# A change to a kernel

A Trainium2 kernel in raw Bass. Each change is traced through the code before it is run; then its result is given, and at the end why.

## The inputs

From the reference program:

~~~python
D_MODEL = 1024
BATCH = 1
SEQ = 256
DEPTH = 1
HEAD_DIM = 64
ATT_WIDTH = D_MODEL // 2
RWKV_WIDTH = D_MODEL - ATT_WIDTH
ATT_HEADS = ATT_WIDTH // HEAD_DIM
RWKV_HEADS = RWKV_WIDTH // HEAD_DIM
MIX_WIDTH = ATT_WIDTH + RWKV_WIDTH
DILATED_PATTERNS = ((128, 1), (512, 4), (2048, 16))
DECAY_LORA = 64
AAA_LORA = 64
GATE_LORA = 128
SHIFT_WIDTH = 3 * RWKV_WIDTH + DECAY_LORA + AAA_LORA + GATE_LORA
IN_WIDTH = 3 * ATT_WIDTH + SHIFT_WIDTH
PEER_N_KEYS = 128
PEER_N_EXPERTS = PEER_N_KEYS * PEER_N_KEYS
PEER_HEADS = 8
PEER_KEY_DIM = 256
PEER_TOPK = 16
PEER_TOKEN_BLOCK = 128
NORM_EPS = 1e-6
LNX_EPS = 64e-5
MASK_VALUE = -1e30
DEPTH_2 = 2
ROPE_THETA = 10000.0
GM_HEADS = D_MODEL // 2 // HEAD_DIM
GM_CHUNK = 128
NSA_HEADS = D_MODEL // 2 // HEAD_DIM
NSA_KV = NSA_HEADS // 4
NSA_HPG = NSA_HEADS // NSA_KV
CMP_LEN = 32
CMP_STRIDE = 16
SEL_BLOCK = 64
SEL_TOPN = 8
WINDOW = 512
Q_BLOCK = 128
POOL_WIDTH = D_MODEL // 2
POOL_WINDOWS = (2, 4, 8, 16)
S5_GROUP_CH = 16
def setup_inputs(seed=0):
    out = dict(first_inputs(seed))
    for name, value in second_inputs(seed + 1).items():
        if name != "x":
            out[name + "_2"] = value
    return out
def setup_inputs(seed=0):
    import zlib
    import numpy as np
    out = dict(_drawn_inputs(seed))
    spreads = {}
    factors = {'norm1_g': 2.911,
     'q_norm_g': 8.0,
     'k_norm_g': 8.0,
     'w_decay_up': 5.082,
     'k_k': 3.239,
     'lnx_g': 5.521,
     'lnx_b': 31.437,
     'norm2_g': 7.29}
    for name, (base, spread) in spreads.items():
        noise = np.random.default_rng([zlib.crc32(name.encode()), seed]).standard_normal(out[name].shape)
        drawn = base * np.exp(spread * noise) if base else spread * noise
        out[name] = __import__('jax').numpy.asarray(drawn.astype(out[name].dtype))
    for name, factor in factors.items():
        out[name] = (out[name] * factor).astype(out[name].dtype)
    return out
~~~

## The kernel

This version passes the check below. Parts that the changes do not touch are left out, as marked.

~~~python
from contextlib import ExitStack, contextmanager
import numpy as np
# ... lines 3 to 8 stand in the diff
AXX = mybir.AxisListType.X
P = 128
S = 256
TT = S // P
D = 1024
KT = D // P
# ... lines 15 to 20 stand in the diff
TOPK = 16
SLOTS = NH * TOPK
NEG = -1e30
NC_CMP = (S - 32) // 16 + 1
S5T = 16
NORM_EPS = 1e-6
T_ADA, T_IN_TOK, T_IN, T_OUT, T_QUERY = 48, 4, 22, 8, 16
T_FFN = 3 * FJ
T_EV_TOK, T_EV, T_GLU = 7, 12, 4
TOTAL = (T_ADA + T_IN_TOK + T_IN + T_OUT + T_QUERY + 4 * T_FFN + T_EV_TOK + T_EV + T_OUT + KT + T_GLU + KT)
# ... lines 31 to 66 left out
        self.now = 0
# ... lines 68 to 70 left out
    def one(self):
        self.now += 1
        return 1
def over_tiles(eng, first, count, body):
    turns = count // RING if count >= 2 * RING else 0
# ... lines 76 to 81 left out
def build(nc, A):
    with ExitStack() as ctx:
        def sb(name, shape, dt=F32, where=ctx):
            return where.enter_context(nc.sbuf_tensor(name, shape, dt))
        def sem(name):
            return ctx.enter_context(nc.semaphore(name))
# ... lines 88 to 93 stand in the diff
        vecs = sb("vecs", [P, NVEC])
        mats = sb("mats", [P, len(MATS), P])
        mod = sb("mod", [P, 48])
# ... lines 97 to 102 stand in the diff
        stored = sem("stored")
        tables = counter()
        sets = [[sem(f"stage{j}_{i}") for i in range(14)] for j in range(2)]
        stages = [0]
        stream = [0]
        def vec(name, i=0):
            return vecs[:, VEC[name][0] + i:VEC[name][0] + i + 1]
        def vec_all(name):
            return vecs[:, VEC[name][0]:VEC[name][1]]
        def mat(name):
            return mats[:, MAT[name], :]
        @contextmanager
        def stage():
# ... lines 116 to 121 left out
                    def _(pool):
                        pool.sem_clear(range(other[0].num, other[0].num + len(other)))
                yield block, mine
        def take(count):
            stream[0] += count
# ... lines 127 to 133 stand in the diff
        with stage() as (block, _):
            @block.sync
            def _(sp):
                for i in range(RING):
                    sp.dma_start(ring[:, i, :], A["stream"][i]).then_inc(loaded[i], 16)
            @block.scalar
            def _(act):
                act.dma_start(vecs[:, :], A["vecs"]).then_inc(consts_in, 16)
# ... lines 142 to 149 stand in the diff
                refill(sp, first, T_ADA)
# ... lines 151 to 185 stand in the diff
                @block.vector
                def _(dve):
                    n = counter()
                    dve.wait_ge(summed, 1)
                    nc.vector.tensor_scalar(rstd[:, :], ps[:, 0, 0:S], 1.0 / D, NORM_EPS, ALU.mult,
                                            ALU.add).then_inc(scaled, 1)
                    dve.wait_ge(root, 1)
                    nc.vector.reciprocal(rstd[:, :], rstd[:, :]).then_inc(v, 1)
# ... lines 194 to 278 stand in the diff
                    down(1, 7)
                    with pe.Fori(0, FJ // 2 - 2) as g:
# ... lines 281 to 283 left out
                        down(3, 13, g)
# ... lines 285 to 323 stand in the diff
            with ExitStack() as tmp, stage() as (block, (scored, shifted, maxed, exped, probs_ready, turned, turned_back,
# ... lines 325 to 328 left out
                done = [u for u in range(U) if u == U - 1 or units[u + 1]["j"] != units[u]["j"]]
# ... lines 330 to 396 left out
                                nc.vector.tensor_tensor(stat[:, g, 4:6], stat[:, g, 4:6], units[g]["gate"],
                                                        ALU.mult).then_inc(v, 1)
# ... lines 399 to 430 left out
        zT = sb("zT", [P, T_IN, S], where=mixer)
        vtok = sb("vtok", [P, TT, 512], where=mixer)
# ... lines 433 to 501 left out
        alpha, beta, kappa, rho = (sb(n, [P, 2, 4, S], where=wkv) for n in ("alpha", "beta", "kappa", "rho"))
# ... lines 503 to 509 left out
        logw = sb("logw", [P, 2, 4, S], where=feat)
# ... lines 511 to 513 left out
        with stage() as (block, (ups_in, squashed, raised, sig_done, v, kk_scaled, summed, *_)):
            @block.sync
            def _(sp):
                sp.dma_start(lora[:, :, :], A["lora_up"]).then_inc(ups_in, 16)
                sp.dma_start(g_up[:, :], A["g_up"]).then_inc(ups_in, 16)
# ... lines 519 to 542 left out
            def _(dve):
# ... lines 544 to 548 left out
                dve.wait_ge(sig_done, 16)
                nc.vector.tensor_scalar(logw[:, :, :, :].rearrange("p d a t -> p (d a t)"),
                                        logw[:, :, :, :].rearrange("p d a t -> p (d a t)"),
# ... lines 552 to 562 stand in the diff
                    nc.tensor.matmul(ps[:, b, :], mat("blockones"), sq[:, 2 * b:2 * b + 2, :].rearrange(flat),
                                     start=True, stop=True).then_inc(summed, 1)
                for j in range(4):
                    nc.tensor.matmul(ps[:, 2 + j // 2, j % 2 * S:j % 2 * S + S], g_up[:, j * P:(j + 1) * P],
                                     zT[:, 21, :], start=True, stop=True).then_inc(gated, 1)
# ... lines 568 to 588 left out
            def _(dve):
                n = counter()
                for b in range(2):
                    dve.wait_ge(summed, b + 1)
                    nc.vector.tensor_scalar(inv[:, 2 * b:2 * b + 2, :].rearrange(flat), ps[:, b, :], 1e-12, None,
                                            ALU.max).then_inc(kk_ready, 1)
                for d in range(2):
# ... lines 596 to 607 stand in the diff
                    nc.vector.tensor_tensor(off[:, d], pair[0], pair[1], ALU.subtract).then_inc(exp_in, 1)
                    dve.wait_ge(exp_in, d + 1)
                    nc.vector.tensor_tensor(carry[:, d, :], cum[:, d, :, P - 1:P].rearrange("p a b -> p (a b)"),
                                            off[:, d, :, P:P + 1].rearrange("p a b -> p (a b)"),
                                            ALU.subtract if d == 0 else ALU.add).then_inc(carry_in, 1)
# ... lines 613 to 633 left out
                for d in range(2):
# ... lines 635 to 645 left out
                    nc.vector.tensor_tensor(alpha[:, d], alpha[:, d], kk[:, :, :], ALU.mult).then_inc(v, n.one())
                    nc.vector.tensor_tensor(rho[:, d], rho[:, d], rT, ALU.mult).then_inc(v, n.one())
                dve.wait_ge(bonus_sum, 2)
                for b in range(2):
                    nc.vector.tensor_tensor(bonus[:, 2 * b:2 * b + 2, :].rearrange(flat), ps[:, 4 + b, :],
# ... lines 651 to 657 stand in the diff
            jobs += [(bk_tok[:, d, i, :], (beta, kappa)[i][:, d], d) for d in range(2) for i in range(2)]
# ... lines 659 to 666 left out
            def _(dve):
                for n, (dst, _, _) in enumerate(jobs):
                    if n % 2 == 0:
                        dve.wait_ge(turned, n + 1)
                        nc.vector.tensor_copy(dst, ps[:, n, :])
            @block.scalar
            def _(act):
                for n, (dst, _, _) in enumerate(jobs):
                    if n % 2:
# ... lines 676 to 685 stand in the diff
        def banks(b):
# ... lines 687 to 691 left out
        for first_chunk in (True, False):
            for d in range(2):
                c = d if first_chunk else 1 - d
                cols = slice(c * P, c * P + P)
                with stage() as (block, (products, masked, y_used, x_ready, xt_ready, level_in, g_ready, v, sa_ready,
# ... lines 697 to 714 stand in the diff
                                    last = nc.tensor.matmul(ps[:, bank + h // 4, h % 4 * P:h % 4 * P + P],
                                                            left[:, h, :], right[:, h, :], start=True, stop=True)
                                last.then_inc(counted, 1)
# ... lines 718 to 836 left out
            def _(act):
                act.wait_ge(centred, 1)
                nc.scalar.activation(ysq, y, ACT.Square).then_inc(squared, 1)
                act.wait_ge(root_in, 1)
                nc.scalar.activation(st[:, 1, :], st[:, 1, :], ACT.Sqrt).then_inc(root, 1)
# ... lines 842 to 895 left out
                def _(sp):
                    sp.dma_start(subkeys[:, :, :], A["subkeys"]).then_inc(keys_in, 16)
# ... lines 898 to 928 left out
        at = sb("at", [P, TT, 2, NH, TOPK], U32, where=pick)
# ... lines 930 to 969 left out
            def _(pool):
                nc.gpsimd.iota(digits[:, :], [[1, TOPK]], base=0, channel_multiplier=0,
                               allow_small_or_imprecise_dtypes=True).then_inc(counted, 1)
            @block.scalar
            def _(act):
                act.wait_ge(exp_in, 1)
                nc.scalar.activation(gates[:, :, :], gates[:, :, :], ACT.Exp).then_inc(exped, 1)
# ... lines 977 to 1019 left out
        TURNS = SLOTS // (2 * BATCH)
# ... lines 1021 to 1058 left out
                def _(act):
                    for t in range(TT):
                        act.wait_ge(logits, t + 1)
                        nc.scalar.activation(weights[:, t, :], weights[:, t, :], ACT.Gelu).then_inc(gelued, 1)
# ... lines 1063 to 1095 left out
        with stage() as (block, (turned, *_)):
# ... lines 1097 to 1104 left out
            def _(dve):
                for k in range(KT):
                    dve.wait_ge(turned, k + 1)
                    nc.vector.scalar_tensor_tensor(xT[:, k, :], ps[:, k, 0:S], mod[:, 40 + k:41 + k], xT[:, k, :],
                                                   ALU.mult, ALU.add)
# ... lines 1110 to 1117 stand in the diff
        et = sb("et", [P, TT, T_EV_TOK * P], where=even)
# ... lines 1119 to 1130 left out
            def _(sp):
                sp.dma_start(ws[:, :, :], A["gm_w"]).then_inc(tables_in, 16)
                sp.dma_start(gb[:, :, :], A["gm_b"]).then_inc(tables_in, 16)
# ... lines 1134 to 1284 left out
        for j in range(4):
            for g in range(2):
                h, r = j + 4 * g, slice(g * HD, (g + 1) * HD)
                base = dict(po=g * HD, j=4 + j, q=ez[r, 4 + j, :])
                units.append(dict(base, n=NC_CMP, k=kcmp[r, :], bias=cmp_mask[:, :, :], v=[vcmp[:, r]],
                                  gate=cmp_gate[:, :, h]))
                for b, keys_at, v_at in ((1, 10, 512), (2, 11, 640)):
                    units.append(dict(base, n=S, k=ez[r, keys_at, :], bias=causal[:, :, :],
                                      v=[et[:, t, v_at + g * HD:v_at + (g + 1) * HD] for t in range(TT)],
                                      gate=gl[:, :, h, b]))
        attention(units, mix, "nsa")
# ... lines 1296 to 1309 stand in the diff
            sums_a = sb("sums_a", [P, 4, S], where=tmp)
            sums_b = sb("sums_b", [P, 4, S], where=tmp)
            @block.sync
            def _(sp):
                sp.dma_start(pw[:, :, :], A["pool_w"].rearrange("g c d -> c g d")).then_inc(pool_in, 16)
                sp.dma_start(inv_count[:, :, :], A["inv_count"]).then_inc(pool_in, 16)
# ... lines 1316 to 1339 left out
            def _(pe):
                pe.wait_ge(pooled, 1)
                for g in range(4):
                    nc.tensor.matmul(ps[:, g, 0:S], pw[:, g, :], sums_a[:, g, :], start=True, stop=True
                                     ).then_inc(mapped, 1)
# ... lines 1345 to 1357 left out
            def _(sp):
                sp.dma_start(s5_b[:, :, :, :], A["s5_b"]).then_inc(b_in, 16)
                sp.dma_start(s5_c[:, :, :, :], A["s5_c"]).then_inc(b_in, 16)
# ... lines 1361 to 1371 left out
                def step(ins):
                    ins.then_inc(v, n.one())
                    dve.wait_ge(v, n.now)
# ... lines 1375 to 1503 left out
        with stage() as (block, (skipped, gelued, *_)):
            @block.vector
            def _(dve):
                for j in range(4):
                    nc.vector.scalar_tensor_tensor(oz[:, 4 + j, :], oz[:, 4 + j, :], vec("s5_d", j), ps[:, 2 + j, 0:S],
                                                   ALU.mult, ALU.add).then_inc(skipped, 1)
            @block.scalar
            def _(act):
# ... lines 1512 to 1518 stand in the diff
            def _(sp):
                refill(sp, first, T_GLU)
# ... lines 1521 to 1551 stand in the diff
            @block.sync
            def _(sp):
                sp.dma_start(A["out"].rearrange("(k p) t -> p k t", p=P), hT[:, :, :]).then_inc(stored, 16)
                sp.wait_ge(stored, 16)
def tiles_of(w, order=None):
    k, n = w.shape
    t = w.reshape(k // P, P, n // P, P).transpose(2, 1, 0, 3).reshape(n // P, P, -1)
# ... lines 1559 to 1565 stand in the diff
        g, u = tiles_of(f["ffn_w_gate_2"][layer, which]), tiles_of(f["ffn_w_up_2"][layer, which])
# ... lines 1567 to 1627 left out
    end = np.arange(NC_CMP) * 16 + 31
# ... lines 1629 to 1632 left out
    inv = np.float32(10000.0) ** (-np.arange(half, dtype=np.float32) / half)
# ... lines 1634 to 1649 left out
~~~

## The check

Each version is built for the chip and then run in the instruction-level simulator with its race detector on. The run must end, and the outputs must be finite and agree with the reference within bounds. A version can fail by a data race, a semaphore race, a deadlock, NaN or inf, wrong values, a read of memory that it has not written, or a refusal by the build. The simulator fills memory that was never written with NaN and refuses most reads of bytes that still belong to an earlier tile. The race detector takes semaphore waits and drains, with what follows from them, as order. Queue order serves between TensorE's matmuls and transposes, except in the row-tile case below; on another engine it does not order a compute instruction's write after an earlier compute instruction's read, whatever the distance. It also counts as data races, when nothing orders them, two engines on one PSUM bank and 32-partition quadrant, reads included; two matmuls from different row tiles of one tiling mode into one bank and quadrant; and two Pool instructions in which different Q7 cores both read or both write the same 16 partitions, the cores being counted from each operand's start partition. A wait on an engine's compute instruction covers its earlier compute instructions. Most reads of SBUF or PSUM bytes last written under another tensor's name are refused, padding included.

## Change 1, to the kernel above

~~~diff
--- before.py
+++ after.py
@@ -3,6 +3,7 @@
 import concourse.bass as bass
 from concourse import mybir
 F32 = mybir.dt.float32
+F32R = mybir.dt.float32r
 U32 = mybir.dt.uint32
 ACT = mybir.ActivationFunctionType
 ALU = mybir.AluOpType
@@ -15,6 +16,8 @@
 HD = 64
 NH = 8
 RING = 6
+PAIRS = 3
+AHEAD = 2
 FFN = 2816
 FJ = FFN // P
 NE = 128
@@ -88,6 +91,8 @@
         ring = sb("ring", [P, RING, D])
         xT = sb("xT", [P, KT, S])
         hT = sb("hT", [P, KT, S])
+        srch, srcl = sb("srch", [P, KT, S], F32R), sb("srcl", [P, KT, S], F32R)
+        wh, wl = sb("wh", [P, PAIRS, D], F32R), sb("wl", [P, PAIRS, D], F32R)
         mix = sb("mix", [P, KT, S])
         sq = sb("sq", [P, KT, S])
         rstd = sb("rstd", [P, S])
@@ -97,6 +102,8 @@
         gs = sb("gs", [P, 2, KT])
         ps = ctx.enter_context(nc.psum_tensor("ps", [P, 8, 512], F32))
         loaded = [sem(f"tile_loaded{i}") for i in range(RING)]
+        high_done = sem("high_done")
+        tiles_freed = sem("tiles_freed")
         tiles_used = sem("tiles_used")
         consts_in = sem("consts_in")
         table_in = sem("table_in")
@@ -127,7 +134,7 @@
             return stream[0] - count
         def refill(sp, first, count):
             def load(i, slot, turn):
-                sp.wait_ge(tiles_used, i + (first + 1))
+                sp.wait_ge(tiles_freed, i + (first + 1))
                 sp.dma_start(ring[:, slot, :], A["stream"][bass.ds(i + (first + RING), 1)]
                              .rearrange("a p n -> (a p) n")).then_inc(loaded[slot], 16)
             over_tiles(sp, first, min(count, TOTAL - RING - first), load)
@@ -142,8 +149,38 @@
                 act.dma_start(xT[:, :, :], A["xT"].rearrange("(k p) t -> p k t", p=P)).then_inc(consts_in, 16)
                 act.dma_start(mats[:, :, :], A["mats"].rearrange("m p n -> p m n")).then_inc(consts_in, 16)
                 act.wait_ge(consts_in, 48)
-        with ExitStack() as tmp, stage() as (block, (c_ready, *_)):
+        def high(act, tile, turns=0):
+            n = tile - T_ADA
+            act.wait_ge(loaded[tile % RING], turns * 16 + 16 * (tile // RING + 1))
+            if n >= PAIRS:
+                act.wait_ge(tiles_used, turns * RING + (n - PAIRS + 1))
+            nc.scalar.activation(wh[:, n % PAIRS, :], ring[:, tile % RING, :], ACT.Copy).then_inc(high_done, 1)
+        def low(dve, tile, turns=0):
+            n = tile - T_ADA
+            dve.wait_ge(high_done, turns * RING + (n + 1))
+            nc.vector.tensor_tensor(wl[:, n % PAIRS, :], ring[:, tile % RING, :],
+                                    wh[:, n % PAIRS, :].bitcast(F32), ALU.subtract).then_inc(tiles_freed, 1)
+        def product(out, tile, k, source, start, stop, turns=0, weights_move=False, src=None):
+            n = (tile - T_ADA) % PAIRS
+            w = wh[:, n, k * P:(k + 1) * P], wl[:, n, k * P:(k + 1) * P]
+            for p, (a, b) in enumerate(((0, 0), (0, 1), (1, 0))):
+                left, right = (source[b], w[a]) if weights_move else (w[a], source[b])
+                last = nc.tensor.matmul(out, left, right, start=(start and p == 0), stop=(stop and p == 2),
+                                        skip_group_check=True)
+            return last
+        def split_high(act, src, gain, done):
+            for k in range(KT):
+                nc.scalar.activation(srch[:, k, :], src[:, k, :], ACT.Copy, scale=gain(k) if gain else 1.0
+                                     ).then_inc(done, 1)
+        def split_low(dve, src, gain, high_part, done):
+            for k in range(KT):
+                dve.wait_ge(high_part, k + 1)
+                nc.vector.scalar_tensor_tensor(srcl[:, k, :], src[:, k, :], gain(k) if gain else 1.0,
+                                               srch[:, k, :].bitcast(F32), ALU.mult, ALU.subtract).then_inc(done, 1)
+        CHUNKS = 6 * D // D
+        with ExitStack() as tmp, stage() as (block, (c_ready, columns, v, *_)):
             cs = sb("cs", [P, KT], where=tmp)
+            acc = sb("acc", [P, CHUNKS, D], where=tmp)
             first = take(T_ADA)
             @block.sync
             def _(sp):
@@ -151,35 +188,50 @@
             @block.scalar
             def _(act):
                 nc.scalar.activation(cs[:, :], vec_all("c"), ACT.Silu).then_inc(c_ready, 1)
-            @block.tensor
-            def _(pe):
-                pe.wait_ge(c_ready, 1)
-                def tile(i, slot, turn):
-                    pe.wait_ge(loaded[slot], turn * 16 + 16)
-                    for k in range(KT):
-                        last = nc.tensor.matmul(ps[:, 0, bass.ds(i, 1)], ring[:, slot, k * P:(k + 1) * P],
-                                                cs[:, k:k + 1], start=(k == 0), stop=(k == KT - 1))
-                    last.then_inc(tiles_used, 1)
-                over_tiles(pe, first, T_ADA, tile)
+                for n in range(AHEAD):
+                    high(act, T_ADA + n)
             @block.vector
             def _(dve):
-                dve.wait_ge(tiles_used, first + T_ADA)
-                nc.vector.tensor_tensor(mod[:, :], ps[:, 0, 0:48], vec_all("ada_b"), ALU.add).then_inc(c_ready, 1)
-                dve.wait_ge(c_ready, 2)
+                dve.wait_ge(c_ready, 1)
+                assert CHUNKS == RING
+                for u in range(CHUNKS):
+                    dve.wait_ge(loaded[u], 16)
+                    nc.vector.tensor_scalar(acc[:, u, :], ring[:, u, :], cs[:, 0:1], None, ALU.mult
+                                            ).then_inc(tiles_freed, 1)
+                with dve.Fori(1, KT) as g:
+                    for u in range(CHUNKS):
+                        dve.wait_ge(loaded[u], g * 16 + 16)
+                        dve.wait_ge(tiles_freed, g * RING + u)
+                        nc.vector.scalar_tensor_tensor(acc[:, u, :], ring[:, u, :], cs[:, bass.ds(g, 1)],
+                                                       acc[:, u, :], ALU.mult, ALU.add).then_inc(tiles_freed, 1)
+                for n in range(AHEAD):
+                    low(dve, T_ADA + n)
+                dve.wait_ge(columns, 1)
+                nc.vector.tensor_tensor(mod[:, :], ps[:, 0, 0:48], vec_all("ada_b"), ALU.add).then_inc(v, 1)
+                dve.wait_ge(v, 1)
                 for n, name in ((0, "norm1_g"), (1, "norm2_g")):
                     nc.vector.scalar_tensor_tensor(gs[:, n, :], mod[:, 24 * n + 8:24 * n + 16], 1.0, vec_all(name),
                                                    ALU.add, ALU.mult)
+            @block.tensor
+            def _(pe):
+                for u in range(CHUNKS):
+                    pe.wait_ge(tiles_freed, first + T_ADA - CHUNKS + u + 1)
+                    for j in range(KT):
+                        last = nc.tensor.matmul(ps[:, 0, u * KT + j:u * KT + j + 1], acc[:, u, j * P:(j + 1) * P],
+                                                mat("ones")[:, 0:1], start=True, stop=True)
+                last.then_inc(columns, 1)
         def rms_norm(gain, shift):
             with stage() as (block, (squared, summed, scaled, root, v, *_)):
                 @block.scalar
                 def _(act):
-                    nc.scalar.activation(sq[:, :, :], xT[:, :, :], ACT.Square).then_inc(squared, 1)
+                    for k in range(KT):
+                        nc.scalar.activation(sq[:, k, :], xT[:, k, :], ACT.Square).then_inc(squared, 1)
                     act.wait_ge(scaled, 1)
                     nc.scalar.activation(rstd[:, :], rstd[:, :], ACT.Sqrt).then_inc(root, 1)
                 @block.tensor
                 def _(pe):
-                    pe.wait_ge(squared, 1)
                     for k in range(KT):
+                        pe.wait_ge(squared, k + 1)
                         last = nc.tensor.matmul(ps[:, 0, 0:S], mat("ones"), sq[:, k, :], start=(k == 0),
                                                 stop=(k == KT - 1))
                     last.then_inc(summed, 1)
@@ -194,85 +246,155 @@
                     dve.wait_ge(v, n())
                     for k in range(KT):
                         nc.vector.scalar_tensor_tensor(hT[:, k, :], xT[:, k, :], gain(k), rstd[:, :], ALU.mult,
-                                                       ALU.mult).then_inc(v, 1)
-                        if shift:
-                            dve.wait_ge(v, n())
+                                                       ALU.mult).then_inc(v, n.one())
+                    if shift:
+                        for k in range(KT):
+                            dve.wait_ge(v, k + 2)
                             nc.vector.tensor_scalar(hT[:, k, :], hT[:, k, :], shift(k), None, ALU.add)
-        def project(count, src, evacuate, tok_count=0, tok_evacuate=None):
-            with stage() as (block, (bank_free, *_)):
+        def mean_square(pe, squared, summed):
+            for k in range(KT):
+                pe.wait_ge(squared, k + 1)
+                last = nc.tensor.matmul(ps[:, 3, 0:S], mat("ones"), sq[:, k, :], start=(k == 0), stop=(k == KT - 1))
+            last.then_inc(summed, 1)
+        def take_rstd(dve, summed, scaled, root, inverted):
+            dve.wait_ge(summed, 1)
+            nc.vector.tensor_scalar(rstd[:, :], ps[:, 3, 0:S], 1.0 / D, NORM_EPS, ALU.mult, ALU.add).then_inc(scaled, 1)
+            dve.wait_ge(root, 1)
+            nc.vector.reciprocal(rstd[:, :], rstd[:, :]).then_inc(inverted, 1)
+            dve.wait_ge(inverted, 1)
+        def project(count, src, evacuate, tok_count=0, tok_evacuate=None, gain=None):
+            with stage() as (block, (bank_free, src_high, src_low, squared, summed, scaled, root, inverted, *_)):
                 first = take(tok_count + count)
+                total = tok_count + count
+                splits = min(total, TOTAL - AHEAD - first)
                 @block.sync
                 def _(sp):
-                    refill(sp, first, tok_count + count)
+                    refill(sp, first, total)
+                @block.scalar
+                def _(act):
+                    split_high(act, src, gain, src_high)
+                    if gain:
+                        for k in range(KT):
+                            nc.scalar.activation(sq[:, k, :], src[:, k, :], ACT.Square).then_inc(squared, 1)
+                        high(act, first + AHEAD)
+                        act.wait_ge(scaled, 1)
+                        nc.scalar.activation(rstd[:, :], rstd[:, :], ACT.Sqrt).then_inc(root, 1)
+                    begin = 1 if gain else 0
+                    turns = (splits - begin) // RING
+                    if turns >= 2:
+                        with act.Fori(0, turns) as g:
+                            for u in range(RING):
+                                high(act, first + AHEAD + begin + u, g)
+                    else:
+                        turns = 0
+                    for i in range(begin + turns * RING, splits):
+                        high(act, first + AHEAD + i)
                 @block.tensor
                 def _(pe):
+                    def ready(i, tile, turns):
+                        pe.wait_ge(tiles_freed, turns * RING + (tile + 1))
+                        pe.wait_ge(bank_free, turns * RING + (i + 1))
                     for i in range(tok_count):
-                        slot, turn = (first + i) % RING, (first + i) // RING
-                        pe.wait_ge(loaded[slot], turn * 16 + 16)
-                        pe.wait_ge(bank_free, i + 1)
+                        ready(i, first + i, 0)
                         for t in range(TT):
                             for k in range(KT):
-                                last = nc.tensor.matmul(ps[:, i % 2, t * P:(t + 1) * P], src[:, k, t * P:(t + 1) * P],
-                                                        ring[:, slot, k * P:(k + 1) * P], start=(k == 0),
-                                                        stop=(k == KT - 1))
+                                if i == 0:
+                                    pe.wait_ge(src_low, k + 1)
+                                cols = slice(t * P, (t + 1) * P)
+                                last = product(ps[:, i % 2, cols], first + i, k, (srch[:, k, cols], srcl[:, k, cols]),
+                                               k == 0, k == KT - 1, weights_move=True)
                         last.then_inc(tiles_used, 1)
-                    at = first + tok_count
-                    def tile(i, slot, turn):
-                        bank = 2 + (slot - at) % RING % 2
-                        pe.wait_ge(loaded[slot], turn * 16 + 16)
-                        pe.wait_ge(bank_free, i + (tok_count + 1))
+                    def tile(i, turns=0):
+                        ready(i, first + i, turns)
                         for k in range(KT):
-                            last = nc.tensor.matmul(ps[:, bank, 0:S], ring[:, slot, k * P:(k + 1) * P], src[:, k, :],
-                                                    start=(k == 0), stop=(k == KT - 1))
+                            if i == 0:
+                                pe.wait_ge(src_low, k + 1)
+                            last = product(ps[:, i % 2, 0:S], first + i, k, (srch[:, k, :], srcl[:, k, :]), k == 0,
+                                           k == KT - 1)
                         last.then_inc(tiles_used, 1)
-                    over_tiles(pe, at, count, tile)
+                    begin = tok_count
+                    if gain:
+                        tile(0)
+                        mean_square(pe, squared, summed)
+                        begin = 1
+                    turns = (total - begin) // RING
+                    if turns >= 2:
+                        with pe.Fori(0, turns) as g:
+                            for u in range(RING):
+                                tile(begin + u, g)
+                    else:
+                        turns = 0
+                    for i in range(begin + turns * RING, total):
+                        tile(i)
                 @block.vector
                 def _(dve):
                     dve.sem_inc(bank_free, 2)
+                    split_low(dve, src, gain, src_high, src_low)
+                    if gain:
+                        low(dve, first + AHEAD)
+                        take_rstd(dve, summed, scaled, root, inverted)
+                    def out(i, turns=0, at=None):
+                        dve.wait_ge(tiles_used, turns * RING + (first + i - T_ADA + 1))
+                        evacuate((i if at is None else at) - tok_count, ps[:, i % 2, 0:S]).then_inc(bank_free, 1)
                     for i in range(tok_count):
-                        dve.wait_ge(tiles_used, first + i + 1)
+                        low(dve, first + AHEAD + i)
+                        dve.wait_ge(tiles_used, first + i - T_ADA + 1)
                         tok_evacuate(i, ps[:, i % 2, 0:S].rearrange("p (t f) -> p t f", t=TT)).then_inc(bank_free, 1)
-                    at = first + tok_count
-                    def tile(i, slot, turn):
-                        dve.wait_ge(tiles_used, i + (at + 1))
-                        evacuate(i, ps[:, 2 + (slot - at) % RING % 2, 0:S]).then_inc(bank_free, 1)
-                    over_tiles(dve, at, count, tile)
+                    begin = tok_count
+                    if gain:
+                        out(0)
+                        begin = 1
+                    turns = (splits - begin) // RING
+                    if turns >= 2:
+                        with dve.Fori(0, turns) as g:
+                            for u in range(RING):
+                                low(dve, first + AHEAD + begin + u, g)
+                                out(begin + u, g, g * RING + (begin + u))
+                    else:
+                        turns = 0
+                    for i in range(begin + turns * RING, total):
+                        if i < splits:
+                            low(dve, first + AHEAD + i)
+                        out(i)
         def one(tensor, i):
             return tensor[:, bass.ds(i, 1), :].rearrange("p a t -> p (a t)")
-        def swiglu():
-            with ExitStack() as tmp, stage() as (block, (silu_done, act_ready, *_)):
-                sl = sb(f"sl{stream[0]}", [P, 2, S], where=tmp)
-                hid = sb(f"hid{stream[0]}", [P, 2, S], where=tmp)
+        def swiglu(gain):
+            with ExitStack() as tmp, stage() as (block, (src_high, src_low, squared, summed, scaled, root, inverted,
+                                                         gate_ready, silu_done, up_ready, hid_ready, hid_high, act_ready,
+                                                         *_)):
+                tag = stream[0]
+                gt, up, hid = (sb(f"{n}{tag}", [P, 2, S], where=tmp) for n in ("gt", "up", "hid"))
+                hidh, hidl = (sb(f"{n}{tag}", [P, 2, S], F32R, where=tmp) for n in ("hidh", "hidl"))
                 first = take(T_FFN)
                 ACC = 4
+                splits = min(T_FFN, TOTAL - AHEAD - first) + AHEAD
+                def used(at):
+                    return first - T_ADA + at + 1
                 @block.sync
                 def _(sp):
                     refill(sp, first, T_FFN)
                 @block.tensor
                 def _(pe):
-                    def use(at, turns):
-                        slot = (first + at) % RING
-                        pe.wait_ge(loaded[slot], turns * 16 + 16 * ((first + at) // RING + 1))
-                        return slot
                     def gate_up(j, at, turns=0):
                         if j >= 2:
-                            pe.wait_ge(act_ready, turns * 2 + (j - 1))
+                            pe.wait_ge(up_ready, turns * 2 + (j - 1))
                         for q in range(2):
-                            slot = use(at + q, turns)
+                            pe.wait_ge(tiles_freed, turns * RING + (first + at + q + 1))
                             for k in range(KT):
-                                last = nc.tensor.matmul(ps[:, j % 2, q * S:(q + 1) * S],
-                                                        ring[:, slot, k * P:(k + 1) * P], hT[:, k, :],
-                                                        start=(k == 0), stop=(k == KT - 1))
+                                if j == 0 and q == 0:
+                                    pe.wait_ge(src_low, k + 1)
+                                last = product(ps[:, j % 2, q * S:(q + 1) * S], first + at + q, k,
+                                               (srch[:, k, :], srcl[:, k, :]), k == 0, k == KT - 1)
                             last.then_inc(tiles_used, 1)
                     def down(j, at, turns=0, begin=False, end=False):
                         pe.wait_ge(act_ready, turns * 2 + (j + 1))
-                        slot = use(at, turns)
+                        pe.wait_ge(tiles_freed, turns * RING + (first + at + 1))
                         for d in range(KT):
-                            last = nc.tensor.matmul(ps[:, ACC + d // 2, d % 2 * S:(d % 2 + 1) * S],
-                                                    ring[:, slot, d * P:(d + 1) * P], hid[:, j % 2, :],
-                                                    start=(begin and d % 2 == 0), stop=end, skip_group_check=True)
+                            last = product(ps[:, ACC + d // 2, d % 2 * S:(d % 2 + 1) * S], first + at, d,
+                                           (hidh[:, j % 2, :], hidl[:, j % 2, :]), begin and d % 2 == 0, end)
                         last.then_inc(tiles_used, 1)
                     gate_up(0, 0)
+                    mean_square(pe, squared, summed)
                     gate_up(1, 2)
                     down(0, 4, begin=True)
                     gate_up(2, 5)
@@ -285,39 +407,65 @@
                     gate_up(FJ - 1, T_FFN - 4)
                     down(FJ - 2, T_FFN - 2)
                     down(FJ - 1, T_FFN - 1, end=True)
-                def gated(j):
-                    return 2 if j == 0 else 3 * j + 1
+                def hidden_tiles(eng, step):
+                    step(0)
+                    step(1)
+                    with eng.Fori(0, FJ // 2 - 2) as g:
+                        step(2, g)
+                        step(3, g)
+                    step(FJ - 2)
+                    step(FJ - 1)
                 @block.scalar
                 def _(act):
-                    def silu(j, turns=0):
-                        act.wait_ge(tiles_used, turns * RING + (first + gated(j)))
+                    split_high(act, xT, gain, src_high)
+                    for k in range(KT):
+                        nc.scalar.activation(sq[:, k, :], xT[:, k, :], ACT.Square).then_inc(squared, 1)
+                    high(act, first + AHEAD)
+                    act.wait_ge(scaled, 1)
+                    nc.scalar.activation(rstd[:, :], rstd[:, :], ACT.Sqrt).then_inc(root, 1)
+                    def step(j, turns=0):
+                        def weight(at):
+                            if at < splits:
+                                high(act, first + at, turns)
+                        weight(3 * j + 3)
+                        act.wait_ge(gate_ready, turns * 2 + (j + 1))
+                        nc.scalar.activation(gt[:, j % 2, :], gt[:, j % 2, :], ACT.Silu).then_inc(silu_done, 1)
+                        weight(3 * j + 4)
+                        weight(3 * j + 5)
+                        act.wait_ge(hid_ready, turns * 2 + (j + 1))
                         if j >= 2:
-                            act.wait_ge(act_ready, turns * 2 + (j - 1))
-                        nc.scalar.activation(sl[:, j % 2, :], ps[:, j % 2, 0:S], ACT.Silu).then_inc(silu_done, 1)
-                    silu(0)
-                    silu(1)
-                    with act.Fori(0, FJ // 2 - 1) as g:
-                        silu(2, g)
-                        silu(3, g)
+                            act.wait_ge(tiles_used, turns * RING + used(3 * (j - 2) + 4))
+                        nc.scalar.activation(hidh[:, j % 2, :], hid[:, j % 2, :], ACT.Copy).then_inc(hid_high, 1)
+                    hidden_tiles(act, step)
                 @block.vector
                 def _(dve):
-                    def gate(j, turns=0):
+                    split_low(dve, xT, gain, src_high, src_low)
+                    low(dve, first + AHEAD)
+                    take_rstd(dve, summed, scaled, root, inverted)
+                    def step(j, turns=0):
+                        def weight(at):
+                            if at < splits:
+                                low(dve, first + at, turns)
+                        weight(3 * j + 3)
+                        dve.wait_ge(tiles_used, turns * RING + used(1 if j == 0 else 3 * j))
+                        nc.vector.tensor_tensor(gt[:, j % 2, :], ps[:, j % 2, 0:S], rstd[:, :], ALU.mult
+                                                ).then_inc(gate_ready, 1)
+                        nc.vector.tensor_tensor(up[:, j % 2, :], ps[:, j % 2, S:2 * S], rstd[:, :], ALU.mult
+                                                ).then_inc(up_ready, 1)
+                        weight(3 * j + 4)
                         dve.wait_ge(silu_done, turns * 2 + (j + 1))
-                        if j >= 2:
-                            dve.wait_ge(tiles_used, turns * RING + (first + 3 * (j - 2) + 5))
-                        nc.vector.tensor_tensor(hid[:, j % 2, :], ps[:, j % 2, S:2 * S], sl[:, j % 2, :],
-                                                ALU.mult).then_inc(act_ready, 1)
-                    gate(0)
-                    gate(1)
-                    with dve.Fori(0, FJ // 2 - 1) as g:
-                        gate(2, g)
-                        gate(3, g)
-                    dve.wait_ge(tiles_used, first + T_FFN)
+                        dve.wait_ge(up_ready, turns * 2 + (j + 1))
+                        nc.vector.tensor_tensor(hid[:, j % 2, :], up[:, j % 2, :], gt[:, j % 2, :], ALU.mult
+                                                ).then_inc(hid_ready, 1)
+                        weight(3 * j + 5)
+                        dve.wait_ge(hid_high, turns * 2 + (j + 1))
+                        nc.vector.tensor_tensor(hidl[:, j % 2, :], hid[:, j % 2, :], hidh[:, j % 2, :].bitcast(F32),
+                                                ALU.subtract).then_inc(act_ready, 1)
+                    hidden_tiles(dve, step)
+                    dve.wait_ge(tiles_used, used(T_FFN - 1))
                     for b in range(4):
-                        nc.vector.scalar_tensor_tensor(xT[:, 2 * b:2 * b + 2, :].rearrange("p a t -> p (a t)"),
-                                                       ps[:, ACC + b, :], 0.5,
-                                                       xT[:, 2 * b:2 * b + 2, :].rearrange("p a t -> p (a t)"),
-                                                       ALU.mult, ALU.add)
+                        pair = xT[:, 2 * b:2 * b + 2, :].rearrange("p a t -> p (a t)")
+                        nc.vector.scalar_tensor_tensor(pair, ps[:, ACC + b, :], 0.5, pair, ALU.mult, ALU.add)
         def attention(units, out, tag):
             U = len(units)
             WIDE = max(u["n"] for u in units)
@@ -552,11 +700,12 @@
                                         -float(np.exp(-0.5)), None, ALU.mult)
         with ExitStack() as tmp, stage() as (block, (summed, gated, kk_ready, exp_in, exps, v, w, kb_ready, bonus_sum,
                                                      g_done, kk_root, carry_in, *_)):
-            cum = sb("cum", [P, 2, 4, S], where=tmp)
-            off = sb("off", [P, 2, 4, S], where=tmp)
-            inv = sb("inv", [P, 4, S], where=tmp)
-            inv2 = sb("inv2", [P, 2, 4, S], where=tmp)
-            kd = sb("kd", [P, 4, S], where=tmp)
+            cum = zT[:, 0:8, :].rearrange("p (d a) t -> p d a t", d=2)
+            inv2 = hT[:, :, :].rearrange("p (d a) t -> p d a t", d=2)
+            inv = sq[:, 0:4, :]
+            kd = vtok[:, :, :].rearrange("p a (b t) -> p (a b) t", t=S)
+            off = logw[:, :, :, :]
+            mid = sb("mid", [P, 2, 8], where=tmp)
             @block.tensor
             def _(pe):
                 for b in range(2):
@@ -596,12 +745,14 @@
                     for j in range(4):
                         for c in range(2):
                             cols = slice(c * P, c * P + P)
-                            nc.vector.tensor_tensor_scan(off[:, d, j, cols], mat("ones"), logw[:, d, j, cols], 0.0,
+                            nc.vector.tensor_tensor_scan(cum[:, d, j, cols], mat("ones"), logw[:, d, j, cols], 0.0,
                                                          ALU.mult, ALU.add).then_inc(v, n.one())
                     dve.wait_ge(v, n.now)
-                    chunks = off[:, d].rearrange("p a (c t) -> p (a c) t", t=P)
-                    nc.vector.tensor_tensor(cum[:, d].rearrange("p a (c t) -> p (a c) t", t=P), chunks,
-                                            chunks[:, :, P // 2 - 1:P // 2].broadcast_to([P, 8, P]),
+                    chunks = cum[:, d].rearrange("p a (c t) -> p (a c) t", t=P)
+                    nc.vector.tensor_copy(mid[:, d, :], chunks[:, :, P // 2 - 1:P // 2].rearrange("p a b -> p (a b)")
+                                          ).then_inc(v, n.one())
+                    dve.wait_ge(v, n.now)
+                    nc.vector.tensor_tensor(chunks, chunks, mid[:, d, :].unsqueeze(2).broadcast_to([P, 8, P]),
                                             ALU.subtract).then_inc(v, n.one())
                     dve.wait_ge(v, n.now)
                     pair = (cum[:, d], logw[:, d]) if d == 0 else (logw[:, d], cum[:, d])
@@ -651,7 +802,7 @@
                                             vT[:, 2 * b:2 * b + 2, :].rearrange(flat), ALU.mult)
         feat.close()
         solve = ExitStack()
-        v_tok = sb("v_tok", [P, 2, 512], where=solve)
+        v_tok = vtok
         bk_tok = sb("bk_tok", [P, 2, 2, 512], where=solve)
         with stage() as (block, (turned, *_)):
             jobs = [(v_tok[:, c, :], vT, c) for c in range(2)]
@@ -676,10 +827,11 @@
                         act.wait_ge(turned, n + 1)
                         nc.scalar.activation(dst, ps[:, n, :], ACT.Copy)
         states = [sb(f"state{d}", [P, 4, HD], where=solve) for d in range(2)]
-        LT, X, XT, Y, LmT, MT, N1, N2 = (sb(n, [P, NH, P], where=solve) for n in
-                                         ("LT", "X", "XT", "Y", "LmT", "MT", "N1", "N2"))
-        G = sb("G", [P, 512], where=solve)
-        SA = sb("SA", [P, 512], where=solve)
+        def matrices(tensor, n):
+            return tensor[:, 4 * n:4 * n + 4, :].rearrange("p a (b t) -> p (a b) t", t=P)
+        LT, X, XT, Y = matrices(hT, 0), matrices(hT, 1), matrices(zT, 0), matrices(zT, 1)
+        LmT, MT, N1, N2 = matrices(zT, 2), matrices(zT, 3), matrices(sq, 0), matrices(sq, 1)
+        G, SA = mix[:, 4:6, :].rearrange("p a t -> p (a t)"), mix[:, 6:8, :].rearrange("p a t -> p (a t)")
         heads = "p h t -> p (h t)"
         def all_heads(m):
             return mat(m).unsqueeze(1).broadcast_to([P, NH, P])
@@ -697,18 +849,18 @@
                                          y_ready, state_ready, sq_ready, *_)):
                     @block.tensor
                     def _(pe):
-                        def product(bank, left, right, counted):
+                        def outer(bank, left, right, counted):
                             for h in range(NH):
                                 last = nc.tensor.matmul(ps[:, bank + h % 2, h // 2 * P:h // 2 * P + P],
                                                         left[rows(h), d, h // 2, cols],
                                                         right[rows(h), d, h // 2, cols], start=True, stop=True)
                             last.then_inc(counted, 1)
-                        product(0, beta, alpha, products)
-                        product(2, alpha, beta, products)
-                        product(4, kappa, alpha, products)
-                        product(6, beta, rho, products)
+                        outer(0, beta, alpha, products)
+                        outer(2, alpha, beta, products)
+                        outer(4, kappa, alpha, products)
+                        outer(6, beta, rho, products)
                         pe.wait_ge(masked, 3)
-                        product(4, kappa, rho, products)
+                        outer(4, kappa, rho, products)
                         for lv in range(6):
                             def doubling(bank, left, right, counted):
                                 for h in range(NH):
@@ -1110,8 +1262,7 @@
         peer.close()
         def norm_w(layer, which):
             return lambda k: vec("norm_w", (layer * 3 + which) * KT + k)
-        rms_norm(norm_w(0, 0), None)
-        swiglu()
+        swiglu(norm_w(0, 0))
         rms_norm(norm_w(0, 1), None)
         even = ExitStack()
         ez = sb("ez", [P, T_EV, S], where=even)
@@ -1296,14 +1447,12 @@
         nsa.close()
         even.close()
         project(T_OUT, mix, lambda i, src: nc.vector.tensor_tensor(one(xT, i), src, one(xT, i), ALU.add))
-        rms_norm(norm_w(0, 2), None)
-        swiglu()
-        rms_norm(norm_w(1, 0), None)
-        swiglu()
-        rms_norm(norm_w(1, 1), None)
+        swiglu(norm_w(0, 2))
+        swiglu(norm_w(1, 0))
         odd = ExitStack()
         oz = sb("oz", [P, KT, S], where=odd)
-        project(KT, hT, lambda i, src: nc.vector.tensor_scalar(one(oz, i), src, 1.0, None, ALU.mult))
+        project(KT, xT, lambda i, src: nc.vector.tensor_tensor(one(oz, i), src, rstd[:, :], ALU.mult),
+                gain=norm_w(1, 1))
         with ExitStack() as tmp, stage() as (block, (pool_in, v, pooled, mapped, *_)):
             pw = sb("pw", [P, 4, P], where=tmp)
             inv_count = sb("inv_count", [P, 4, S], where=tmp)
@@ -1512,7 +1661,7 @@
                 act.wait_ge(skipped, 4)
                 nc.scalar.activation(oz[:, 4:8, :], oz[:, 4:8, :], ACT.Gelu_apprx_tanh)
         s5.close()
-        with ExitStack() as tmp, stage() as (block, (sig_done, multiplied, *_)):
+        with ExitStack() as tmp, stage() as (block, (src_high, src_low, sig_done, multiplied, *_)):
             sg = sb("sg", [P, 2, S], where=tmp)
             first = take(T_GLU)
             @block.sync
@@ -1521,31 +1670,38 @@
             @block.tensor
             def _(pe):
                 for i in range(T_GLU):
-                    slot, turn = (first + i) % RING, (first + i) // RING
-                    pe.wait_ge(loaded[slot], 16 * turn + 16)
+                    pe.wait_ge(tiles_freed, first + i + 1)
                     for q in range(2):
                         for k in range(4):
-                            last = nc.tensor.matmul(ps[:, i, q * S:(q + 1) * S],
-                                                    ring[:, slot, (4 * q + k) * P:(4 * q + k + 1) * P],
-                                                    oz[:, 4 + k, :], start=(k == 0), stop=(k == 3))
+                            if i == 0 and q == 0:
+                                pe.wait_ge(src_low, k + 1)
+                            last = product(ps[:, i, q * S:(q + 1) * S], first + i, 4 * q + k,
+                                           (srch[:, k, :], srcl[:, k, :]), k == 0, k == 3)
                     last.then_inc(tiles_used, 1)
             @block.scalar
             def _(act):
+                for k in range(4):
+                    nc.scalar.activation(srch[:, k, :], oz[:, 4 + k, :], ACT.Copy).then_inc(src_high, 1)
                 for i in range(T_GLU):
-                    act.wait_ge(tiles_used, first + i + 1)
+                    high(act, first + AHEAD + i)
+                    act.wait_ge(tiles_used, first + i - T_ADA + 1)
                     if i >= 2:
                         act.wait_ge(multiplied, i - 1)
                     nc.scalar.activation(sg[:, i % 2, :], ps[:, i, S:2 * S], ACT.Sigmoid).then_inc(sig_done, 1)
             @block.vector
             def _(dve):
+                for k in range(4):
+                    dve.wait_ge(src_high, k + 1)
+                    nc.vector.tensor_tensor(srcl[:, k, :], oz[:, 4 + k, :], srch[:, k, :].bitcast(F32), ALU.subtract
+                                            ).then_inc(src_low, 1)
                 for i in range(T_GLU):
+                    low(dve, first + AHEAD + i)
                     dve.wait_ge(sig_done, i + 1)
                     nc.vector.tensor_tensor(mix[:, 4 + i, :], ps[:, i, 0:S], sg[:, i % 2, :], ALU.mult
                                             ).then_inc(multiplied, 1)
         odd.close()
         project(KT, mix, lambda i, src: nc.vector.tensor_tensor(one(xT, i), src, one(xT, i), ALU.add))
-        rms_norm(norm_w(1, 2), None)
-        swiglu()
+        swiglu(norm_w(1, 2))
         rms_norm(lambda k: vec("final", k), None)
         assert stream[0] == TOTAL, (stream[0], TOTAL)
         with stage() as (block, _):
@@ -1559,7 +1715,7 @@
     return t if order is None else t[order]
 def layout(a):
     f = {k: np.asarray(v) for k, v in a.items()}
-    parts = [tiles_of(f["ada_w"][0]),
+    parts = [f["ada_w"][0].reshape(KT, P, 6, D).transpose(0, 2, 1, 3).reshape(T_ADA, P, D),
              tiles_of(f["w_in"][0], list(range(8, 12)) + list(range(0, 8)) + list(range(12, 26))),
              tiles_of(f["w_out"][0]), tiles_of(f["peer_w_query"][0])]
     def ffn(layer, which):
~~~

### Trace

1. Hunks in order.
   - `F32R`, `PAIRS = 3` and `AHEAD = 2` are new. `srch/srcl` take 8 KiB each and `wh/wl` 12 KiB each; `high_done` and `tiles_freed` are added.
   - `refill` waits on `tiles_freed` instead of `tiles_used`.
   - Helpers: `high` (ACT writes `wh`), `low` (DVE writes `wl`, frees the ring slot), `product` (three matmuls), `split_high` and `split_low`.
   - The ada stage accumulates on DVE into `acc`, then PE sums columns into bank 0; its `layout` changes to match.
   - `rms_norm` works per k. `mean_square` uses bank 3.
   - `project` is rewritten with banks `i % 2` and optional gain; `swiglu` is rewritten with gain and split hidden tiles.
   - wkv temporaries become views of `zT`, `hT`, `sq`, `vtok`, `logw` and `mix`; `product` there becomes `outer`.
   - Calls to `swiglu` and the odd `project` change, and GLU is rewritten.

2. Ada stage, does the ring count hold? DVE's first six ops wait `loaded[u] >= 16`. Then `g` = 1..7 waits `g * 16 + 16`, at most 128, which is eight loads per slot. Tiles u, u+6, ..., u+42 are eight. The accumulator wait `tiles_freed >= g * RING + u` at g=1, u=0 is 6, so the previous write of `acc[:, 0]` (increment 1) is covered. At g=7, u=5 it is 47, the increment just before. `refill` with first=0 loads tile i+6 after `tiles_freed >= i+1`, the increment of the op that read that slot's old tile. These agree.

3. Ada values. `reshape(KT, P, 6, D).transpose(0, 2, 1, 3)` makes tile 6k+c hold rows kP.. and columns cD... DVE scales by `cs[:, k]`, so `acc[:, c, :]` is the sum over k. PE with `acc` stationary and a ones column moving sums partitions into column `u * KT + j`, 48 in all. PE's wait 43+u matches the last write of `acc[:, u]`. Each output is a single matmul with `start=True`, so clearing the bank's written bits loses nothing: the Trainium skill's PSUM page says only bits are cleared, not data. `columns` orders the DVE read.

4. The first two weight splits in ada. `high(act, 48)` has n=0 and waits `loaded[0] >= 144`, the ninth load. `high(act, 49)` has n=1. Neither needs a slot wait because `wh` slots 0 and 1 are untouched. `low` waits `high_done` 1 and 2, and increments `tiles_freed` to 49 and 50. The ACT read of the ring tile precedes that free through `high_done`. Closed.

5. `rms_norm`: the reciprocal brings `v` to 1, the eight writes bring it to 9, and the shift on k waits `k + 2`. The first is 2, the write of k=0. The last is 9. Closed.

6. `project` at its first use. `take(T_ADA)` is the only earlier printed take, and `parts` puts the `w_in` tiles next, so `first` = 48. The call is in left-out lines; `T_IN_TOK` = 4 and `T_IN` = 22 match the signature's `tok_count` and `count`, and the `layout` order puts the four token tiles first. With them in one call, total = 26 and splits = 26. No gain gives `begin` = 0 and `turns = 26 // 6 = 4`, so the loop branch `with act.Fori(0, turns) as g` is emitted.

7. Does `high` in that loop protect its `wh` slot on every trip? The body is emitted once, with `tile = first + AHEAD + begin + u` a Python number and `turns` the loop register. For u=0: tile = 50, n = 2. The guard is `if n >= PAIRS:`, 2 >= 3, false. So no `act.wait_ge(tiles_used, ...)` exists in the emitted body for u=0. On trip g=0 this is right, since slot 2 is fresh. On trip g=1 the same instruction handles tile 56, true n=8, and writes `wh[:, 2, :]`, whose previous contents belong to n=5 (tile 53). The required wait would be `tiles_used >= 6`; it is absent.

8. Could something else order it? The remaining wait is `loaded[50 % 6 = 2] >= 16 + 144 = 160`. Tile 56 is loaded by `refill` i=2 after `tiles_freed >= 51`, which is `low` of tile 50 (n=2). That says nothing of PE's use of n=5. ACT's previous instruction is g=0, u=5: tile 55, n=7, with static wait `tiles_used >= 7 - 3 + 1 = 5`. Five uses cover n=0..4 only. `high_done` is incremented by ACT itself. PE increments `tiles_used` to 6 only after the last matmul of n=5. So ACT writes `wh[:, 2, :]` with knowledge of n=4 at best, while PE reads that slot for n=5.

9. Is PE really due to read then? PE's token tile i=3 is n=3, and i=5 (n=5) is the second feature tile. It waits `tiles_freed >= 54` and `bank_free`, then reads `wh[:, 5 % 3 = 2]` over 8 k-steps of three matmuls. ACT is released as soon as n=4 is counted, does tile 55 into slot 1, then goes straight to tile 56. The DVE read of `wh[:, 2]` in `low(53)` was in DVE's token trip i=3, ordered before PE's use, but it does not hold ACT for PE. The write and the matmul reads have no order on any schedule. The same gap recurs at g=2 (n=14 over n=11) and g=3.

10. The neighbouring u values: u=1 has n=3, wait `g * 6 + 1`; at g=1 true n=9 needs use of n=6, count 7, which is exactly what it waits. So only u=0 in this first call is bare. Later calls have n far above 3.

11. DVE side of the same slot: `low` for n=8 is in the feature loop, u=0 after the four token trips and two more; DVE has then waited `tiles_used` for `out(5)`, count 6. So `wl[:, 2]` is ordered. Only `wh` is exposed.

12. Other places, briefly. `swiglu` unpacks 13 of 14 semaphores. `gate_up(2)` waits `up_ready >= 1`, the DVE read of bank 0's upper half, queued after the lower-half read. `hidh` waits `used(3 * (j - 2) + 4)`: for j=2, offset 4, which is `down(0)`; right. `mean_square` uses bank 3, apart from the banks 0, 1 and 4 to 7. In wkv, `off` over `logw` is an elementwise in-place subtract after `wait_ge(v, n.now)`. The free space for 40 KiB more in later stages cannot be formed from the printed lines. F32R operands are written as F32R by ACT and DVE before the matmuls.

13. Weighing. A refusal over space cannot be shown. The missing wait in the first `project` is met on trip g=1 and is unordered on every schedule, before attention or wkv is reached. Wrong values could follow from it, but the race detector would report first. The one reservation is that the call's line is left out; a split into separate calls would start the loop at n=6 and hide it. The forecast is a data race between ACT's write of `wh[:, 2, :]` and PE's reads.

Verdict before the run: it fails with a data race (chance of passing: 6 in 100).

### Result

The version failed with a data race.

~~~text
RaceCondition: Single-core race (core 0)
WRITE(wh) without proper synchronization with prior op READ(wh) which is DVE instruction #86, but this WRITE is only synchronized with DVE instructions through #85.
Prior Instruction I-1056 : DVE TensorTensor wait:S[high_done]>=6 out=[dt.float32r@wl_set+2048:[[3072, 128], [1, 1024]]] in=[dt.float32@ring_set+5120:[[6144, 128], [1, 1024]], dt.float32@wh_set+2048:[[3072, 128], [1, 1024]]] op=AluOpType.subtract  update:S[tiles_freed]++1
Current Instruction I-475 : ACT Activation wait:S[tile_loaded2]>=R[Activation_tmp_472] out=[dt.float32r@wh_set+2048:[[3072, 128], [1, 1024]]] in=[dt.float32@ring_set+2048:[[6144, 128], [1, 1024]], 0, 1, 0] func=ActivationFunctionType.Copy  update:S[high_done]++1
~~~

## Trying a fix

Steps 7 and 8 found the missing slot wait. The current write, I-475, is trip g=1 of tile 56 (`tile_loaded2`, `wh_set+2048`, slot 2). The prior I-1056 is `low` of tile 53 (`high_done>=6`, ring slot 5), the DVE read of that slot rather than the PE one.

~~~diff
--- before.py
+++ after.py
@@ -153,5 +153,5 @@
             n = tile - T_ADA
             act.wait_ge(loaded[tile % RING], turns * 16 + 16 * (tile // RING + 1))
-            if n >= PAIRS:
+            if n >= PAIRS - 1:
                 act.wait_ge(tiles_used, turns * RING + (n - PAIRS + 1))
             nc.scalar.activation(wh[:, n % PAIRS, :], ring[:, tile % RING, :], ACT.Copy).then_inc(high_done, 1)
~~~

At u=0 the emitted wait becomes `tiles_used >= 6 * g`: zero on the first trip, 6 for tile 56. PE reaches that count only after waiting for `tiles_freed >= 54`, so both the DVE read and the PE reads of slot 2 are covered. PE's sixth use needs no later split, so no deadlock follows. No space is added. The remaining risk is a second fault in the later views or left-out lines, which the first race stopped short of. Chance of passing: 79 in 100.

The patched version passed the check.

The run confirms that one slot wait was missing: with the guard admitting n = 2, this version ends without a race or wrong values; it was not run on a chip. It is a cure and adds no excess order. At g=0 the new wait is for zero, and from g=1 it holds `high` exactly until PE's use three tiles back. Nothing of the change is given up. Since `high` holds the only guard on a write of `wh`, the printed lines show no other place to mend.

## Why change 1 failed

The deciding rule comes from the code: `if n >= PAIRS:` is a Python test, settled once while the loop body is built, so a copy whose slot is fresh on the first trip keeps no wait on later trips, when the slot is in use.

Before the change nothing needed this guard. PE read the `ring` tiles directly, there was no `wh`, and `refill` waited on `tiles_used` unconditionally for every slot that it reloaded. Wrong values could follow on a chip too: the Trainium skill's architecture page calls unsynced concurrent access to the same memory a real hazard (not run).

The trace in hindsight. The forecast was right. Steps 7 and 8 decided it, and they hold. Step 8's count of 5 against a needed 6 comes from the code; the message shows no `tiles_used` value, but its slots and semaphore counts agree with it.

Step 11 is false in "in the feature loop, u=0": DVE's loop starts at `low(54)`, n=6, so n=8 is u=2, after `out(5)`.

Step 13 names "PE's reads" as the pair; the reported pair is DVE's read in `low(53)`, which step 9 mentions only in passing. The PE pair still follows from the code but stays unreported.

Step 6 rests on the left-out call; the register-held wait on `tile_loaded2` supports its looped form. The space doubt in step 12 is settled: this version built and ran to the race, and the patched version, which changes no allocation, passed.

To carry over. When a wait is guarded by a Python test on an index and the call sits inside a hardware loop, test the guard for every unrolled copy on trip 1 and later, not only trip 0, and list every reader of the slot being overwritten.
